# A change to a kernel

A Trainium2 kernel in raw Bass. Each change is traced through the code before it is run; then its result is given, and at the end why.

## The inputs

From the reference program:

~~~python
D_MODEL = 1024
BATCH = 1
SEQ = 256
DEPTH = 1
CHUNK = 128
N_SGU_GROUPS = 8
SGU_WIDTH = D_MODEL
SGU_GROUP_DIM = SGU_WIDTH // N_SGU_GROUPS
N_HEADS = 8
HEAD_DIM = 128
ATTN_WIDTH = N_HEADS * HEAD_DIM
Q_BLOCK = 128
D_FF = -(-8 * D_MODEL // (3 * 256)) * 256
EPS = 1e-6
_IN_SIZES = (SGU_WIDTH, SGU_WIDTH, ATTN_WIDTH, ATTN_WIDTH, ATTN_WIDTH, D_MODEL, D_MODEL, N_HEADS)
IN_WIDTH = sum(_IN_SIZES)
IN_SPLITS = tuple(int(s) for s in np.cumsum(_IN_SIZES)[:-1])
GRID_W = 64
N_MEM = 256
HEAD_DIM_2 = 64
MIX_WIDTH = D_MODEL
POOL_WIDTH = MIX_WIDTH // 4
POOL_WINDOWS = (2, 4, 8, 16)
POOL_GROUP = POOL_WIDTH // len(POOL_WINDOWS)
MLSTM_WIDTH = MIX_WIDTH // 4
MLSTM_HEADS = MLSTM_WIDTH // HEAD_DIM_2
MLSTM_CHUNK = 128
MLSTM_CONV = 5
ATTN_Q_WIDTH = MIX_WIDTH // 2
ATTN_Q_HEADS = ATTN_Q_WIDTH // HEAD_DIM_2
ATTN_KV_HEADS = ATTN_Q_HEADS // 4
ATTN_KV_WIDTH = ATTN_KV_HEADS * HEAD_DIM_2
ROPE_THETA = 10000.0
IN_COLS = sum(IN_SPLITS_2)
CA_HEADS = 4
N_EXPERTS = 16
def setup_inputs(seed=0):
    out = dict(first_inputs(seed))
    for name, value in second_inputs(seed + 1).items():
        if name != "x":
            out[name + "_2"] = value
    return out
def setup_inputs(seed=0):
    import zlib
    import numpy as np
    out = dict(_drawn_inputs(seed))
    spreads = {}
    factors = {'norm_mix_g_2': 2.904,
     'pool_scale_2': 4.181,
     'mlstm_norm_g_2': 6.765,
     'q_norm_g_2': 8.0,
     'k_norm_g_2': 8.0,
     'norm_mem_g_2': 8.0,
     'norm_ffn_g_2': 3.372}
    for name, (base, spread) in spreads.items():
        noise = np.random.default_rng([zlib.crc32(name.encode()), seed]).standard_normal(out[name].shape)
        drawn = base * np.exp(spread * noise) if base else spread * noise
        out[name] = jnp.asarray(drawn.astype(out[name].dtype))
    for name, factor in factors.items():
        out[name] = (out[name] * factor).astype(out[name].dtype)
    return out
~~~

## The kernel

This version passes the check below. Parts that the changes do not touch are left out, as marked.

~~~python
from contextlib import ExitStack
import numpy as np
import concourse.bass as bass
from concourse import mybir
F32 = mybir.dt.float32
F32R = mybir.dt.float32r
ALU = mybir.AluOpType
ACT = mybir.ActivationFunctionType
AX = mybir.AxisListType
P = 128
TOK, D = 256, 1024
TT = TOK // P
KT = D // P
NC = 512
# ... lines 15 to 17 left out
DFF = 2816
FFT = DFF // P
GU = 256
N_GU = DFF // GU
# ... lines 22 to 26 left out
NE, CAP, EFF = 16, 32, 2048
SLOT = 4096
HALF = SLOT // 2
# ... lines 30 to 32 left out
GU_SLOTS = D // P
DN_SLOTS = EFF // NC
E_SLOTS = GU_SLOTS + DN_SLOTS
BODY = 2
# ... lines 37 to 42 left out
ROW = {}
for _n, _k in VECS:
    ROW[_n] = sum(k for _, k in VECS[:len(ROW)])
# ... lines 46 to 61 left out
def constants():
# ... lines 63 to 69 left out
    for row in (0, LO_ROW):
# ... lines 71 to 87 left out
    for g, w in enumerate(POOL_WINDOWS):
        lo, hi = np.clip(t - w // 2, 0, TOK), np.clip(t + w // 2, 0, TOK)
# ... lines 90 to 92 left out
def build(nc, A, out):
    ctx = ExitStack()
    with ctx:
        def sb(name, width, dt=F32, parts=P):
            return ctx.enter_context(nc.sbuf_tensor(name, [parts, width], dt))
        sems = {}
        def sig(name):
            if name not in sems:
                sems[name] = ctx.enter_context(nc.semaphore(name))
            return sems[name]
# ... lines 103 to 115 left out
        junkA = sb("junkA", NC)
        off, arena_width = {}, 0
        as_f32r = {}
        with ExitStack() as parts:
            for region, width, dt in (("ring", SLOTS * SLOT, F32), ("split", 4 * HALF, F32R), ("big", 3 * TT * D, F32R),
                                      ("hT", 2 * KT * TOK, F32R), ("aux", FFT * TOK, F32R), ("tail", 512, F32),
# ... lines 122 to 124 left out
                                      ("xn", TT * D, F32R), ("vs", TT * D, F32R)):
                as_f32r[region] = parts.enter_context(nc.sbuf_tensor(f"{region}_r", [P, width], dt))
# ... lines 127 to 129 left out
        arena = sb("arena", arena_width)
        def at(region, width):
            return arena[:, off[region]:off[region] + width]
        round_r, c_pair, m_pair, gates_r = (as_f32r[region] for region in ("round", "c_pair", "m_pair", "gates"))
        gain2, wf, wg2, brow = (at(region, width) for region, width in
                                (("gain2", D), ("wf", KT * H1), ("wg2", KT * 16), ("brow", NBROW)))
        xn_b, vs_b = at("xn", TT * D), at("vs", TT * D)
        ring = at("ring", SLOTS * SLOT)
        big = at("big", 3 * TT * D)
        hT_b = at("hT", KT * TOK)
        aux = at("aux", H1 * 3 * P)
        ya_b = at("ya", TT * D)
# ... lines 142 to 148 stand in the diff
        for i in range(2):
            o = i * KT * (H1 + 16)
            WF.append(gates_r[:, o:o + KT * H1])
            WG.append(gates_r[:, o + KT * H1:o + KT * (H1 + 16)])
        W_HI, W_LO = ([as_f32r["split"][:, (2 * i + b) * HALF:(2 * i + b + 1) * HALF] for b in range(2)] for i in range(2))
        YA = ya_b.rearrange("p (t n) -> p t n", t=TT)
        VS = vs_b[:, :].rearrange("p (t n) -> p t n", t=TT)
# ... lines 156 to 163 left out
        assert off["tail"] + 512 == (X_SLOTS + 1) * SLOT == off["round"] and arena_width >= (X_SLOTS + EXTRA) * SLOT
# ... lines 165 to 191 left out
        OCS = [as_f32r["vs"][:, :].rearrange("p (h b n) -> p h b n", h=4, b=2)[:, :, b, :] for b in range(2)]
        SQ4 = [sb_b[:, 0:D], junkA[:, :], vs_b[:, 0:NC]]
# ... lines 194 to 196 left out
        KTt = big[:, 2048:4096].rearrange("p (h n) -> p h n", h=H1)
        VA = big[:, 4096:6144].rearrange("p (t n) -> p t n", t=TT)
        PB = aux.rearrange("p (h n) -> p h n", h=H1)
        PTb = xn_b[:, 0:1536].rearrange("p (h n) -> p h n", h=4)
        VROWS = aux[0:NROW, 0:P]
        ROUND_IN = big[:, 2048:2048 + NROUND]
# ... lines 203 to 208 stand in the diff
        GS = vs_b[:, 1024:2048].rearrange("p (t n) -> p t n", t=TT)
        XC = x_res[:, 0:256].rearrange("p (k n) -> p k n", k=KT)
        GSC = x_res[:, 256:512].rearrange("p (t r n) -> p t r n", t=TT, r=4)
        GC = x_res[:, 512:768].rearrange("p (t n) -> p t n", t=TT)
        SL = x_res[:, 768:1280]
        HE = x_res[:, 1280:1792]
        HTE = vs_b[:, 0:512].rearrange("p (c n) -> p c n", c=4)
        DN = vs_b[:, 512:1024]
        TKW = vs_b[0:NE, 1280:1536]
# ... lines 218 to 230 left out
        RS = st[:, 304:324]
# ... lines 232 to 244 left out
        psA = ctx.enter_context(nc.psum_tensor("psA", [P, 4, NC], F32))
        psB = ctx.enter_context(nc.psum_tensor("psB", [P, 4, NC], F32))
        ML_PRODUCT = (psB[:, 0, :], psB[:, 3, :])
        ML_SPREAD = (psB[:, 1:3, :], psA[:, 2:4, :])
        plan = []
        where = {}
        pieces = {}
# ... lines 252 to 256 left out
        def add(name, parts, halves=None):
# ... lines 258 to 271 left out
        def add_cols(name, w, c0, n=NC, halves=None):
            src = k_major(w)
# ... lines 274 to 276 left out
        def add_rows(name, w, k0, nk, halves=None):
            src = k_major(w)
# ... lines 279 to 329 left out
        def after_slot(eng, name):
            if name in pieces:
                eng.wait_ge(sig("piece_used"), pieces[name][-1][0] + 1)
            else:
                eng.wait_ge(sig("slot_used"), X_SLOTS + plain_no[name] + 1)
        TURNS = ("n1", "mg", "n2", "n3", "n4", "n5")
# ... lines 336 to 338 left out
        ROOTS = dict(n1=(R1, VV[:, 0:2], power[:, 0:2]), ln=MEAN, post1=MEAN, n2=MEAN, post2=MEAN, n3=MEAN,
# ... lines 340 to 343 left out
        SPLIT_TURNS, TILE_TURNS = TURNS[0:5], TURNS[5:6]
# ... lines 345 to 354 left out
        def lo_signal(n):
            first, last = pieces["mqk"][0][0], pieces["mqk"][-1][0]
            if first <= n <= last:
                return sig("lo2_ready"), n - first + 1
            return sig("lo_ready"), n + 1 - (last + 1 - first) * (n > last)
# ... lines 360 to 365 left out
        def _(sp):
# ... lines 367 to 372 left out
            def load(i):
                if i >= SLOTS:
                    last = names[i - SLOTS]
                    if last in pieces:
                        sp.wait_ge(*lo_signal(pieces[last][-1][0]))
                    else:
                        after_slot(sp, last)
                for b, (dst, src) in enumerate(plan[i]):
                    sp.dma_start(dst, src).then_inc(sig("first_half_loaded") if i + b == 0 else loaded_sem(i), 16)
# ... lines 382 to 389 left out
            def expert_load(n, e=None):
                q, j = divmod(n, E_SLOTS)
                if j < GU_SLOTS:
                    w = A["expert_w_gu_2"][0].rearrange("e k n -> (e k) n")
                    row = pair_count(e, BODY * D, q * D + j * P)
                else:
                    w = A["expert_w_down_2"][0].rearrange("e (r k) n -> (e r) (k n)", k=4)
                    row = pair_count(e, BODY * EFF // 4, q * EFF // 4 + (j - GU_SLOTS) * P)
                src = w[row:row + P, :] if type(row) is int else w[bass.ds(row, P), :]
                if is_end(n, e):
                    s = x_slot[x_place(n, False)[0]]
                    sp.dma_start(s[:, 0:HALF], src[:, 0:HALF]).then_inc(sig("extra_loaded"), 16)
                    sp.dma_start(s[:, HALF:SLOT], src[:, HALF:SLOT]).then_inc(expert_signal(n, False), 16)
                    return
                sp.dma_start(x_slot[x_place(n, e is None)[0]], src).then_inc(expert_signal(n, e is None), 16)
# ... lines 405 to 410 left out
            sp.wait_ge(*lo_signal(pieces["wq"][-1][0]))
# ... lines 412 to 417 left out
            sp.wait_ge(*lo_signal(pieces["wo"][-1][0]))
# ... lines 419 to 442 left out
        def _(pe):
            used = [0]
# ... lines 445 to 461 left out
            def passes(name, b, xs, tag=None, count=True):
                n, view = pieces[name][b]
                shape = dict(k=view.shape[1])
                if count and b == 0:
                    assert where[name] == used[0], name
                    used[0] += 1
                for j in range(3):
                    if j != 1:
                        pe.wait_ge(*(lo_signal(n) if j == 2 else (sig("hi_ready"), n + 1)))
                    w = (W_LO if j == 2 else W_HI)[n % 2].rearrange("p (k n) -> p k n", **shape)
                    def wait_x(k, j=j):
                        if tag and j < 2:
                            pe.wait_ge(sig(("xh_ready", "xl_ready")[j]), SPLIT_TURNS.index(tag) * 4 + k // 2 + 1)
                    yield j, xs[1 if j == 1 else 0], w, wait_x
            def tok_major_split(pair, name, tag=None, rows=(0, 1)):
                h = KT // 2
                for b in rows:
                    for j, x, w, wait_x in passes(name, b, HTS, tag):
# ... lines 480 to 485 left out
                    ins.then_inc(sig("piece_used"), 1)
            def feat_major_split(pair, name, tag=None, rows=(0, 1), feats=(0, 1)):
                for b in rows:
                    for f in feats:
                        for j, x, w, wait_x in passes(name, b, HTS, tag if f == 0 else None, count=(f == 0)):
                            for k in range(KT):
                                wait_x(k)
                                ins = pe.matmul(psA[:, 2 * pair + b, f * TOK:(f + 1) * TOK], w[:, k, f * P:(f + 1) * P], x[:, k, :],
# ... lines 494 to 499 stand in the diff
            def gate_product(parts, n, ps, tag=None):
                for j, (wi, xi) in enumerate(((0, 0), (1, 0), (0, 1))):
                    for k in range(KT):
                        if tag and j != 1:
                            pe.wait_ge(sig(("xh_ready", "xl_ready")[xi]), SPLIT_TURNS.index(tag) * 4 + k // 2 + 1)
                        ins = pe.matmul(ps[0:n, 0, 0:TOK], parts[wi][:, k * n:(k + 1) * n], HTS[xi][:, k, :],
                                        start=(j == 0 and k == 0), stop=(j == 2 and k == KT - 1))
                return ins
            def transposes(tag, src, made=None, tiles=range(KT)):
                for t in range(TT):
                    if tag == "n1":
                        pe.wait_ge(sig(f"x{t}_loaded"), 16)
                    elif made is None:
                        pe.wait_ge(sig("rows_normed"), NORMS.index(tag) * TT + t + 1)
                    else:
                        pe.wait_ge(sig(made[0]), made[1])
                    for k in tiles:
                        ins = pe.transpose(psB[:, k // 2, (k % 2) * TOK + t * P:(k % 2) * TOK + (t + 1) * P],
                                           src[:, t, k * P:(k + 1) * P], ident)
                        if t == TT - 1 and k % 2 == 1:
                            ins.then_inc(sig("turned"), 1)
            def turn_tile(tag, ps, t, x_ready):
                for k in range(KT):
                    pe.wait_ge(sig(x_ready), 2 * t + k // (KT // 2) + 1)
                    ins = pe.transpose(ps[:, k // 2, (k % 2) * TOK + t * P:(k % 2) * TOK + (t + 1) * P],
# ... lines 525 to 531 left out
            keep_warm(psA[:, 1, :], 2, X[:, 0, 0:NC])
# ... lines 533 to 621 left out
            for f in range(CA_H):
                if f == 2:
                    pe.wait_ge(sig("x1_ready"), 1)
                if f == CA_H - 1:
                    pe.wait_ge(sig("mk_ready"), 1)
                    transposes("n2", XN)
                for k in range(KT):
                    ins = pe.matmul((psB[:, 2, :], psA[:, 3, :])[f // 2][:, (f % 2) * TOK:(f % 2 + 1) * TOK], w[:, k, f * P:(f + 1) * P],
                                    MEMT[:, k, :], start=(k == 0), stop=(k == KT - 1))
                if f == 1:
                    ins.then_inc(sig("mk_mm"), 1)
            done(ins)
            for c in range(N_GU):
                if c == 1:
# ... lines 636 to 642 stand in the diff
                    ks = range(i + 2 * b, i + 2 * b + 2)
                    pe.wait_ge(sig("hf_ready"), ks[-1] // 2 + 1)
                    for j, x, w, _ in passes(name, b, HFS):
                        for k in ks:
                            for t in range(TT):
                                for c in range(2):
                                    ins = pe.matmul(psB[:, 2 * c + t, :], x[:, k, t * P:(t + 1) * P], w[:, k - ks[0], c * NC:(c + 1) * NC],
                                                    start=(k == 0 and j == 0), stop=(k == FFT - 1 and j == 2))
                    ins.then_inc(sig("piece_used"), 1)
            pe.wait_ge(sig("hf_ready"), N_GU)
# ... lines 653 to 663 left out
            feat_major_split(1, "mqk", rows=(0,), feats=(0,))
# ... lines 665 to 668 left out
            feat_major_split(1, "mqk", rows=(0,), feats=(1,))
            feat_major_split(1, "mqk", rows=(1,))
# ... lines 671 to 691 left out
            def ml_scores(h):
                ps, products = ML_SPREAD[h % 2], ML_PRODUCT[h % 2]
# ... lines 694 to 828 left out
                        turn_tile("n4", psB, c, "x3_ready")
# ... lines 830 to 834 left out
            def residual_sum(c, t, half):
                sl = slice(half * TOK, (half + 1) * TOK)
                return pe.matmul(psA[:, 2 * c + t, sl], ident, X[:, t, c * NC + sl.start:c * NC + sl.stop], start=(half == 0), stop=(half == 1),
                                 skip_group_check=True)
            def queries(f):
                for j, x, w, wait_x in passes("wq", f // 2, HT4, "n4" if f == 0 else None, count=(f % 2 == 0)):
# ... lines 841 to 844 left out
                ins.then_inc(sig("qc_mm" if f % 2 == 0 else "piece_used"), 1)
# ... lines 846 to 868 left out
            def ca_out(h):
                n = pieces["wo"][h // 2][0]
                w_hi, w_lo = ((W_HI, W_LO)[i][n % 2].rearrange("p (k n) -> p k n", k=2) for i in range(2))
                if h % 2 == 0:
# ... lines 873 to 876 left out
                    pe.wait_ge(sig("hi_ready"), n + 1)
                    pe.wait_ge(*lo_signal(n))
# ... lines 879 to 889 left out
                if h % 2 == 1:
                    ins.then_inc(sig("piece_used"), 1)
# ... lines 892 to 957 left out
            pe.wait_ge(sig("rows_normed"), NORMS.index("n5") * TT + TT)
# ... lines 959 to 961 left out
            def expert_pair(e=None):
                for q in range(BODY):
# ... lines 964 to 1005 left out
                    for j in range(DN_SLOTS):
                        if end and j > 0:
                            keep_warm(psB[:, 3, :], 2)
                        for c2 in range(2):
                            if c2 == 0 or end and j == DN_SLOTS - 1:
                                w = expert_slot(GU_SLOTS + j, c2 if end and j == DN_SLOTS - 1 else None)
                            for n in range(2):
                                for r in range(2):
                                    c = 2 * c2 + r
                                    g = 2 * n + r
                                    ins = pe.matmul(psB[32 * g:32 * g + 32, 2, :], HTE[:, c, 32 * j:32 * j + 32],
                                                    w[:, c * D + n * NC:c * D + (n + 1) * NC],
                                                    start=(j == 0 and c2 == 0), stop=(j == DN_SLOTS - 1 and c2 == 1),
                                                    skip_group_check=True)
                        ins.then_inc(sig("slot_used"), 1)
                    pe.wait_ge(sig("e_dn"), pair_count(e, BODY, q + 1))
                    for n, t in LAST_SUMS:
                        pe.matmul(psA[:, 2 * n + t, :], GC[64 * n:64 * n + 64, t, :], DN[64 * n:64 * n + 64, :],
                                  start=False, stop=True, skip_group_check=True).then_inc(sig("sums"), 1)
# ... lines 1025 to 1029 left out
        def _(act):
            a = nc.scalar
            def tile_copies(tag, t, dst):
                for b in range(0, 4, 2):
                    act.wait_ge(sig("turned"), turn_no(tag, max(b, 2 - 2 * t), t))
                    a.copy(dst[:, 2 * b:2 * b + 2, t * P:(t + 1) * P],
                           turned_last(t, b).rearrange("p (k n) -> p k n", k=2)).then_inc(sig("hT_act"), 1)
            SQ5 = [XN[:, 0, :], XN[:, 1, 0:NC], XN[:, 1, NC:D]]
            def stream_square(x_ready, i, junk):
                t, c0, n = ((0, 0, D), (1, 0, NC), (1, NC, NC))[i]
                act.wait_ge(sig(x_ready), i + 2)
                a.activation(junk[i], X[:, t, c0:c0 + n], ACT.Square, accum_out=SS[:, i:i + 1]).then_inc(sig("squares"), 1)
            def split_hi(name, b=None):
                for n, view in pieces[name] if b is None else pieces[name][b:b + 1]:
                    i = where[name]
                    if n == 0:
                        act.wait_ge(sig("first_half_loaded"), 16)
                    else:
                        act.wait_ge(loaded_sem(i), loaded_no(i))
                    if n >= 2:
                        act.wait_ge(sig("piece_used"), n - 1)
                    a.copy(W_HI[n % 2].rearrange("p (k n) -> p k n", k=view.shape[1]), view).then_inc(sig("hi_ready"), 1)
            def operand_hi(tag, row=None, banks=range(4)):
                for b in banks:
                    act.wait_ge(sig("turned"), turn_no(tag, b))
                    for k in (2 * b, 2 * b + 1):
                        src = psB[:, b, (k % 2) * TOK:(k % 2 + 1) * TOK]
                        scale = 1.0 if row is None else cols[:, row + k:row + k + 1]
                        ins = a.activation(HTS[0][:, k, :], src, ACT.Copy, scale=scale)
                    ins.then_inc(sig("xh_ready"), 1)
            def square(tag, src):
                ins = a.activation(XN[:, 0, :], src, ACT.Square, accum_out=SS[:, 0:1])
                ins.then_inc(sig("squares"), 1)
            act.wait_ge(sig("x0_loaded"), 16)
            square("n1", X[:, 0, :])
            act.wait_ge(sig("cols_ready"), 1)
            operand_hi("n1", ROW["mix_pre_g"], banks=(0, 1))
            split_hi("vs0", 0)
            operand_hi("n1", ROW["mix_pre_g"], banks=(2, 3))
            split_hi("vs0", 1)
            def from_pair(c, name, dst, func, signal):
                after_slot(act, f"{name}{c}")
                for t in range(TT):
                    ins = a.activation(dst[:, t, c * NC:(c + 1) * NC], psA[:, 2 * c + t, :], func, scale=R1[:, t:t + 1])
                ins.then_inc(sig(signal), 1)
            split_hi("vs1")
            act.wait_ge(sig("root_ready"), 1)
            from_pair(0, "vs", VS, ACT.Gelu_apprx_tanh, "vs_gelu")
            split_hi("u0")
            from_pair(1, "vs", VS, ACT.Gelu_apprx_tanh, "vs_gelu")
            act.wait_ge(sig("rounded_loaded"), 16)
            a.copy(round_r[:, 0:NROUND], ROUND_IN)
            a.copy(R("ident"), ident).then_inc(sig("consts_rounded"), 1)
            act.wait_ge(sig("z1_ready"), 1)
            ze, zl = (xn_b[0:H1, i * TOK:(i + 1) * TOK] for i in (1, 2))
            a.activation(ze, ze, ACT.Exp, scale=-1.0).then_inc(sig("z1_exp"), 1)
            act.wait_ge(sig("z1_exp"), 1)
            a.activation(zl, ze, ACT.Ln, bias=1.0).then_inc(sig("z1_ln"), 1)
            split_hi("u1")
            from_pair(0, "u", YA, ACT.Gelu_apprx_tanh, "u_gelu")
            split_hi("ga0")
            from_pair(1, "u", YA, ACT.Gelu_apprx_tanh, "u_gelu")
            split_hi("ga1")
            from_pair(0, "ga", SG, ACT.Sigmoid, "ga_sig")
            split_hi("q0")
            from_pair(1, "ga", SG, ACT.Sigmoid, "ga_sig")
            split_hi("q1")
            split_hi("k0")
            split_hi("k1")
# ... lines 1099 to 1108 left out
            def turned1(grp):
                act.wait_ge(sig("pt1_tr"), grp + 1)
                a.copy(PTb[:, :, :], psB[:, :, 0:3 * P]).then_inc(sig("pt1_ready"), 1)
            exp1(0)
            split_hi("va1")
            exp1(1)
            split_hi("gb0")
            turned1(0)
            split_hi("gb1")
            act.wait_ge(sig("yag_ready"), 2)
            from_pair(0, "gb", SG, ACT.Sigmoid, "gb_sig")
            split_hi("wout0")
            act.wait_ge(sig("pv1_mm"), 1)
            turned1(1)
            operand_hi("mg", banks=(0, 1))
            from_pair(1, "gb", SG, ACT.Sigmoid, "gb_sig")
            operand_hi("mg", banks=(2, 3))
            split_hi("wout1")
            def post_squares(c):
                after_slot(act, f"wout{c}")
                for t in range(TT):
                    ins = a.activation(junkA[:, :], psA[:, 2 * c + t, :], ACT.Square, accum_out=SS[:, 2 * c + t:2 * c + t + 1])
# ... lines 1131 to 1133 left out
            split_hi("gu0", 0)
            post_squares(1)
            split_hi("gu0", 1)
            def keep_keys(i, ps):
                a.copy(KmT[:, 2 * i:2 * i + 2, :], ps.rearrange("p (f n) -> p f n", f=2)).then_inc(sig("mk_ready"), 1)
            act.wait_ge(sig("x1_ready"), 1)
            square("n2", X[:, 0, :])
            act.wait_ge(sig("mk_mm"), 1)
            act.wait_ge(sig("yb_ready"), 2)
            keep_keys(0, psB[:, 2, :])
            operand_hi("n2", ROW["ffn_pre_g"])
# ... lines 1145 to 1155 stand in the diff
            for i in range(4):
                a.activation(junkA[:, :], psB[:, i, :], ACT.Square, accum_out=SS[:, i:i + 1]).then_inc(sig("post_squares"), 1)
                act.wait_ge(sig("post_squares"), 4 + i + 1)
            act.wait_ge(sig("x2_ready"), 1)
            square("n3", X[:, 0, :])
            split_hi("mqk")
            operand_hi("n3", ROW["norm_mix_g_2"])
            after_slot(act, "wkv1")
            a.copy(Vm, psA[:, 2:4, :]).then_inc(sig("mvm_ready"), 1)
            act.wait_ge(sig("gate_mm"), 1)
            a.copy(GT, psA[0:16, 0, 0:TOK]).then_inc(sig("gates_copied"), 1)
            def taps(b):
                act.wait_ge(sig("piece_used"), pieces["mqk"][b][0] + 1)
                act.wait_ge(sig("cq_zero"), 1)
                a.copy(CQ[:, 2 * b:2 * b + 2, 2:2 + TOK], psA[:, 2 + b, :].rearrange("p (f n) -> p f n", f=2)).then_inc(sig("mqk_ready"), 1)
                act.wait_ge(sig("mqk_ready"), b + 1)
                for c in (2 * b, 2 * b + 1):
                    r = ROW["mlstm_conv_w_2"] + c
                    ins = a.activation(QM[:, c, :], CQ[:, c, 0:TOK], ACT.Copy, scale=cols[:, r:r + 1])
# ... lines 1175 to 1177 left out
            a.activation(ZE[:, :], ZE[:, :], ACT.Exp, scale=-1.0).then_inc(sig("z2_exp"), 1)
            act.wait_ge(sig("z2_exp"), 1)
            a.activation(ZL[:, :], ZE[:, :], ACT.Ln, bias=1.0).then_inc(sig("z2_ln"), 1)
            split_hi("mvo", 0)
            taps(1)
            split_hi("mvo", 1)
            act.wait_ge(sig("conv_done"), 1)
            for c in range(2):
                a.activation(QM[:, c, :], QM[:, c, :], ACT.Silu)
            split_hi("aq", 0)
            act.wait_ge(sig("conv_done"), 2)
            for c in range(2, 4):
                a.activation(QM[:, c, :], QM[:, c, :], ACT.Silu).then_inc(sig("qm_ready"), 1)
            act.wait_ge(sig("tk8_ready"), 1)
            for d in range(2):
                src = TK8[:, (4 + 2 * d) * 8:(6 + 2 * d) * 8].rearrange("p (t h) -> p t h", t=TT)
# ... lines 1194 to 1197 left out
            a.copy(OG, psA[:, 0:2, 256:512]).then_inc(sig("mvo_ready"), 1)
            def ml_exp(h):
                ps = ML_SPREAD[h % 2]
# ... lines 1201 to 1224 left out
            a.copy(QK[:, :, AT_H:AT_H + AT_KV, :], psA[:, 2:4, 0:P].rearrange("p t (h d) -> p t h d", d=AT_D)).then_inc(sig("akvup_ready"), 1)
            a.copy(UP, psA[:, 2:4, 2 * P:4 * P]).then_inc(sig("akvup_ready"), 1)
            a.copy(AV, psA[:, 2:4, P:2 * P]).then_inc(sig("akvup_ready"), 1)
# ... lines 1228 to 1234 left out
            a.copy(KT2, psB[:, 2, 0:TOK]).then_inc(sig("qk2_ready"), 1)
            act.wait_ge(sig("pool_mm"), 2)
            for i in range(2):
                r = ROW["pool_scale_2"] + i
                ins = a.activation(YT[:, i, :], psA[:, 1, i * TOK:(i + 1) * TOK], ACT.Copy, scale=cols[:, r:r + 1])
            ins.then_inc(sig("yt_ready"), 1)
            def at_exp(i):
                for g in range(AT_KV):
# ... lines 1243 to 1246 left out
                    for t in range(TT):
                        c = 8 * t + h
                        ins = a.activation(P2[:, 2 * (i % 2) + g, t, :], psB[:, g, t * TOK:(t + 1) * TOK], ACT.Exp,
                                           bias=NM[:, c:c + 1], scale=RS[:, 10 * t + h:10 * t + h + 1], accum_out=LS[:, c:c + 1])
                    ins.then_inc(sig("p2_exp"), 1)
            def at_turned(i):
                for g in range(AT_KV):
# ... lines 1254 to 1256 left out
                    a.copy(PT2[:, g, :, :], psB[:, 2 + g, :].rearrange("p (k q) -> p k q", k=2)).then_inc(sig("pt2_ready"), 1)
            def at_out(i):
                act.wait_ge(sig("pv2_mm"), i + 1)
                a.copy(YT[:, 4 + i, :], psB[:, 2, 0:TOK]).then_inc(sig("yt_ready"), 1)
# ... lines 1261 to 1267 left out
            at_turned(2)
            at_exp(3)
            at_out(2)
            at_turned(3)
            act.wait_ge(sig("ym_tr"), 1)
            a.copy(YT[:, 2:4, :], psB[:, 0, :].rearrange("p (f n) -> p f n", f=2)).then_inc(sig("yt_ready"), 1)
            split_hi("wq")
            at_out(3)
            stream_square("x3_ready", 0, SQ4)
            stream_square("x3_ready", 1, SQ4)
            operand_hi("n4", ROW["norm_mem_g_2"])
            stream_square("x3_ready", 2, SQ4)
            def ca_queries(f):
                if f % 2 == 0:
                    act.wait_ge(sig("qc_mm"), f // 2 + 1)
                else:
                    act.wait_ge(sig("piece_used"), pieces["wq"][f // 2][0] + 1)
                a.copy(QC[:, f, :], psA[:, f, 0:TOK]).then_inc(sig("qc_ready"), 1)
            def ca_exp(h):
                act.wait_ge(sig("nm3_ready"), h + 1)
                for t in range(TT):
                    c = 8 * t + h
                    ins = a.activation(P3[:, h, t, :], psB[:, h, t * TOK:(t + 1) * TOK], ACT.Exp,
                                       bias=NM[:, c:c + 1], scale=RS[:, t:t + 1], accum_out=LS[:, c:c + 1])
                ins.then_inc(sig("p3_exp"), 1)
            def ca_turned(h):
                act.wait_ge(sig("pt3_tr"), h + 1)
                a.copy(PT3[:, h, :, :], psA[:, 2 + h % 2, :].rearrange("p (k q) -> p k q", k=2)).then_inc(sig("pt3_ready"), 1)
            def ca_out(h):
                act.wait_ge(sig("pv3_mm"), h + 1)
                a.copy(OCS[0][:, h, :], psA[:, h % 2, 0:TOK]).then_inc(sig("oc_ready"), 1)
            ca_queries(0)
            ca_queries(1)
# ... lines 1301 to 1308 stand in the diff
            ca_out(0)
            ca_exp(3)
            ca_turned(2)
            ca_out(1)
            split_hi("wo", 1)
            ca_turned(3)
# ... lines 1315 to 1322 left out
            for t in range(TT):
                ins = a.activation(AFF[:, t, :], psB[:, 2, t * NE:(t + 1) * NE], ACT.Exp, bias=T_a[:, t:t + 1], scale=RR[:, t:t + 1],
                                   accum_out=T_b[:, t:t + 1])
            ins.then_inc(sig("aff_exp"), 1)
            for t in range(TT):
                a.activation(XN[:, t, :], X[:, t, :], ACT.Copy, scale=RR[:, t:t + 1]).then_inc(sig("rows_normed"), 1)
            def expert_pair(e=None):
                for q in range(BODY):
                    act.wait_ge(sig("slot_used"), pair_count(e, B_SLOTS, N_PLAIN + q * E_SLOTS + GU_SLOTS))
                    a.activation(SL, psB[:, 0, :], ACT.Silu).then_inc(sig("e_sl"), 1)
                    act.wait_ge(sig("e_he_tr"), pair_count(e, BODY, q + 1))
                    a.copy(HTE, psB[:, 3, :].rearrange("p (c n) -> p c n", c=4)).then_inc(sig("e_hte"), 1)
# ... lines 1335 to 1338 left out
            for i, (c, t) in enumerate(LAST_SUMS):
                act.wait_ge(sig("sums"), 4 * NE - 3 + i + 1)
                a.activation(junkA[:, :], psA[:, 2 * c + t, :], ACT.Square, accum_out=SS[:, i:i + 1]).then_inc(sig("post_squares"), 1)
                act.wait_ge(sig("post_squares"), 8 + i + 1)
            act.wait_ge(sig("root_ready"), list(ROOTS).index("last0") + 1)
            act.wait_ge(sig("y0_gained"), 2)
            for c in range(2):
                y = XN[:, 0, c * NC:(c + 1) * NC]
                a.activation(y, y, ACT.Copy, scale=RR[:, 0:1]).then_inc(sig("y0_ready"), 1)
        @block.gpsimd
        def _(pool):
            def root(name):
                dst, src, half = ROOTS[name]
                pool.wait_ge(sig("mean_ready"), list(ROOTS).index(name) + 1)
                nc.gpsimd.tensor_tensor(dst, src, half, ALU.pow).then_inc(sig("root_ready"), 1)
# ... lines 1354 to 1375 left out
            def split_lo(name, b=None):
                for n, view in pieces[name] if b is None else pieces[name][b:b + 1]:
                    shape = dict(k=view.shape[1])
                    pool.wait_ge(sig("hi_ready"), n + 1)
                    nc.gpsimd.tensor_tensor(W_LO[n % 2].rearrange("p (k n) -> p k n", **shape), view,
                                            W_HI[n % 2].bitcast(F32).rearrange("p (k n) -> p k n", **shape), ALU.subtract).then_inc(lo_signal(n)[0], 1)
            root("post2")
            root("n3")
            split_lo("mqk")
            for name in ("q2", "k2", "ml", "n4"):
# ... lines 1386 to 1390 left out
        def _(dve):
            v = nc.vector
            chain = [0]
            def link(ins):
                chain[0] += 1
                ins.then_inc(sig("dve_chain"), 1)
                dve.wait_ge(sig("dve_chain"), chain[0])
            def root(ins, name):
                ins.then_inc(sig("mean_ready"), 1)
                dve.wait_ge(sig("root_ready"), list(ROOTS).index(name) + 1)
            def norm_rows(tag):
                link(v.tensor_tensor_reduce(XN[:, 1, :], X[:, 1, :], X[:, 1, :], 1.0, 0.0, ALU.mult, ALU.add, SS[:, 1:2]))
                dve.wait_ge(sig("squares"), NORMS.index(tag) + 1)
                root(v.tensor_scalar(VV[:, 0:2], SS[:, 0:2], 1.0 / D, EPS, ALU.mult, ALU.add), tag)
                for t in range(TT):
                    v.tensor_scalar(XN[:, t, :], X[:, t, :], RR[:, t:t + 1], None, ALU.mult).then_inc(sig("rows_normed"), 1)
            def split_lo(name, b=None):
                for n, view in pieces[name] if b is None else pieces[name][b:b + 1]:
                    shape = dict(k=view.shape[1])
                    dve.wait_ge(sig("hi_ready"), n + 1)
                    v.tensor_tensor(W_LO[n % 2].rearrange("p (k n) -> p k n", **shape), view,
                                    W_HI[n % 2].bitcast(F32).rearrange("p (k n) -> p k n", **shape), ALU.subtract).then_inc(sig("lo_ready"), 1)
            def operand_lo(tag, row=None, banks=range(4), dst=HTS):
                for b in banks:
                    dve.wait_ge(sig("xh_ready"), SPLIT_TURNS.index(tag) * 4 + b + 1)
                    for k in (2 * b, 2 * b + 1):
                        src = psB[:, b, (k % 2) * TOK:(k % 2 + 1) * TOK]
                        hi = HTS[0][:, k, :].bitcast(F32)
                        if row is None:
                            ins = v.tensor_tensor(dst[1][:, k, :], src, hi, ALU.subtract)
                        else:
                            ins = v.scalar_tensor_tensor(dst[1][:, k, :], src, cols[:, row + k:row + k + 1], hi, ALU.mult, ALU.subtract)
                    ins.then_inc(sig("xl_ready"), 1)
            def post_norm(n, ps, g, halves, loaded, done_name):
                dve.wait_ge(sig("gain_loaded"), 16 * loaded)
                for c in range(2):
                    after_slot(dve, halves[c])
                    for t in range(TT):
                        dve.wait_ge(sig("post_squares"), 4 * (n - 1) + 2 * c + t + 1)
                        ins = v.tensor_tensor(XN[:, t, c * NC:(c + 1) * NC], ps[:, 2 * c + t, :], g[:, c * NC:(c + 1) * NC], ALU.mult)
                link(v.tensor_tensor(VV[:, 0:2], SS[:, 0:2], SS[:, 2:4], ALU.add))
                root(v.tensor_scalar(VV[:, 0:2], VV[:, 0:2], 1.0 / D, EPS, ALU.mult, ALU.add), f"post{n}")
                for t in range(TT):
                    ins = v.scalar_tensor_tensor(X[:, t, :], XN[:, t, :], RR[:, t:t + 1], X[:, t, :], ALU.mult, ALU.add)
# ... lines 1435 to 1443 left out
            link(v.tensor_tensor_reduce(XN[:, 1, :], X[:, 1, :], X[:, 1, :], 1.0, 0.0, ALU.mult, ALU.add, SS[:, 1:2]))
            dve.wait_ge(sig("squares"), 1)
            v.tensor_scalar(VV[:, 0:2], SS[:, 0:2], 1.0 / D, EPS, ALU.mult, ALU.add).then_inc(sig("mean_ready"), 1)
            operand_lo("n1", ROW["mix_pre_g"], banks=(0, 1))
            split_lo("vs0", 0)
            operand_lo("n1", ROW["mix_pre_g"], banks=(2, 3))
            split_lo("vs0", 1)
# ... lines 1451 to 1453 left out
            split_lo("vs1")
# ... lines 1455 to 1522 left out
            def copy_va(c):
                after_slot(dve, f"va{c}")
                for t in range(TT):
                    ins = v.tensor_scalar(VA[:, t, c * NC:(c + 1) * NC], psA[:, 2 * c + t, :], R1[:, t:t + 1], None, ALU.mult)
                ins.then_inc(sig("va_ready"), 1)
            def gated(grp):
# ... lines 1529 to 1537 left out
                sl = slice(grp * NC, (grp + 1) * NC)
                v.tensor_tensor(YA[:, :, sl], YA[:, :, sl], SG[:, :, sl], ALU.add).then_inc(sig("yb_ready"), 1)
            copy_k(0)
            split_lo("va0")
            copy_k(1)
            max1(0)
            split_lo("va1")
            copy_va(0)
            max1(1)
            split_lo("gb0")
# ... lines 1548 to 1550 left out
            split_lo("gb1")
            gated(0)
            split_lo("wout0")
            operand_lo("mg", banks=(0, 1))
            gated(1)
            operand_lo("mg", banks=(2, 3))
            split_lo("wout1")
            split_lo("gu0", 0)
            post_norm(1, psA, gain2, ("wout0", "wout1"), 2, "x1_ready")
            norm_rows("n2")
# ... lines 1561 to 1573 stand in the diff
            norm_rows("n3")
            operand_lo("n3", ROW["norm_mix_g_2"])
            w = WR[:, :, 0:NE]
            g = cols[:, ROW["norm_ffn_g_2"]:ROW["norm_ffn_g_2"] + KT]
            v.tensor_tensor(w, w, g.rearrange("p (k a) -> p k a", a=1).to_broadcast([P, KT, NE]), ALU.mult).then_inc(sig("wr_ready"), 1)
            dve.wait_ge(sig("hf_ready"), N_GU)
# ... lines 1580 to 1584 left out
            link(v.tensor_tensor(gz, psB[:, 1, 0:32].rearrange("p (t h) -> p t h", t=TT),
                                 gb_bc.rearrange("p (a h) -> p a h", a=1).to_broadcast([P, TT, 16]), ALU.add))
# ... lines 1587 to 1589 left out
            for d in range(2):
                h4 = slice(4 * d, 4 * d + 4)
# ... lines 1592 to 1595 left out
            def conv(b):
                dve.wait_ge(sig("first_tap"), b + 1)
                for j in range(1, CONV):
                    for c in (2 * b, 2 * b + 1):
                        r = ROW["mlstm_conv_w_2"] + j * 4 + c
                        ins = v.scalar_tensor_tensor(QM[:, c, :], CQ[:, c, j:j + TOK], cols[:, r:r + 1], QM[:, c, :], ALU.mult, ALU.add)
# ... lines 1602 to 1605 left out
            split_lo("mvo", 0)
# ... lines 1607 to 1621 left out
            def ml_decay(h):
                products = ML_PRODUCT[h % 2]
                for d in range(2):
# ... lines 1625 to 1627 left out
                    if d == 0:
                        pieces = ((0, 0, TOK), (TOK, TOK + P, P))
                    else:
                        pieces = ((0, 0, P), (P, TOK, TOK))
# ... lines 1632 to 1668 left out
            v.tensor_scalar(VV_T[:, :, 0:AT_H], VV_T[:, :, 0:AT_H], 1.0 / AT_D, EPS, ALU.mult, ALU.add).then_inc(sig("mean_ready"), 1)
# ... lines 1670 to 1678 left out
            dve.wait_ge(sig("root_ready"), list(ROOTS).index("q2") + 1)
# ... lines 1680 to 1690 left out
            v.tensor_scalar(VV_T[:, :, AT_H:10], VV_T[:, :, AT_H:10], 1.0 / AT_D, EPS, ALU.mult, ALU.add).then_inc(sig("mean_ready"), 1)
# ... lines 1692 to 1696 left out
            dve.wait_ge(sig("root_ready"), list(ROOTS).index("k2") + 1)
# ... lines 1698 to 1702 left out
            def row_max(name, h, bank):
# ... lines 1704 to 1706 left out
                scale = RS.rearrange("p (t h) -> p t h", t=TT)[:, :, h] if name == "s2" else RS[:, 0:2]
                v.tensor_tensor(nm, mx, scale, ALU.mult).then_inc(sig("nm2_ready" if name == "s2" else "nm3_ready"), 1)
# ... lines 1709 to 1718 left out
            def ml_out(step):
# ... lines 1720 to 1737 left out
                elif step == 3:
                    link(v.tensor_reduce(MLV[:, 0:8], sq, AX.X, ALU.add))
                    v.tensor_scalar(MLV[:, 0:8], MLV[:, 0:8], 1.0 / ML_D, EPS, ALU.mult, ALU.add).then_inc(sig("mean_ready"), 1)
                elif step == 4:
                    dve.wait_ge(sig("root_ready"), list(ROOTS).index("ml") + 1)
# ... lines 1743 to 1754 left out
            split_lo("wq")
            def tile_copies(tag, t, dst):
                for b in range(1, 4, 2):
                    dve.wait_ge(sig("turned"), turn_no(tag, max(b, 3 - 2 * t), t))
                    v.tensor_copy(dst[:, 2 * b:2 * b + 2, t * P:(t + 1) * P],
                                  turned_last(t, b).rearrange("p (k n) -> p k n", k=2)).then_inc(sig("hT_dve"), 1)
            def residual_root(tag):
                dve.wait_ge(sig("squares"), 3 + 3 * (tag == "n5") + 3)
                link(v.tensor_tensor(SS[:, 1:2], SS[:, 1:2], SS[:, 2:3], ALU.add))
                root(v.tensor_scalar(VV[:, 0:2], SS[:, 0:2], 1.0 / D, EPS, ALU.mult, ALU.add), tag)
            for t in range(TT):
                for c in range(2):
                    if t == 0:
                        dve.wait_ge(sig("tile_mm"), c + 1)
                    else:
                        after_slot(dve, f"wout2{c}")
                    sl = slice(c * NC, (c + 1) * NC)
                    v.tensor_tensor(X[:, t, sl], X[:, t, sl], psA[:, 2 * c + t, :], ALU.add).then_inc(sig("x3_ready"), 1)
            operand_lo("n4", ROW["norm_mem_g_2"], dst=HT4)
            residual_root("n4")
            link(v.tensor_scalar(RS[:, 0:2], RR[:, 0:2], P ** -0.5, None, ALU.mult))
            def ca_max(h):
                dve.wait_ge(sig("s3_mm"), h + 1)
                row_max("s3", h, h)
            def ca_norm(h):
                over_sum("p3", h, h + 1, P3[:, h])
            def ca_rest(h):
                dve.wait_ge(sig("oc_ready"), h + 1)
# ... lines 1783 to 1790 stand in the diff
            ca_norm(2)
            ca_rest(0)
            ca_norm(3)
            ca_rest(1)
            split_lo("wo", 1)
            ca_rest(2)
            ca_rest(3)
            for t in range(TT):
                for c in range(2):
                    if 2 * t + c < 3:
                        dve.wait_ge(sig("tile_mm"), 2 + 2 * t + c + 1)
                    else:
                        after_slot(dve, "wo")
                    sl = slice(c * NC, (c + 1) * NC)
                    v.tensor_tensor(X[:, t, sl], X[:, t, sl], psB[:, 2 * c + t, :], ALU.add).then_inc(sig("x4_ready"), 1)
# ... lines 1806 to 1817 left out
            src = psB[0:NE, 1, 0:TOK]
            for r in range(CAP // 8):
                link(v.max(M8[:, :], src))
                ins = v.match_replace(TKW, M8[:, :], src, -1.0)
                if r < CAP // 8 - 1:
                    link(ins)
                src = TKW
# ... lines 1825 to 1842 left out
            next_tokens(1, 3, slice(0, 2)).then_inc(sig("e_xc"), 1)
            next_tokens(2, 2, slice(2, 4)).then_inc(sig("e_xc"), 1)
            select(0, 1, 1, NE)
            select(1, 2, 1, NE).then_inc(sig("sel_ready"), 1)
            next_tokens(PARTS, 3, slice(4, KT)).then_inc(sig("e_xc"), 1)
# ... lines 1848 to 1874 left out
            for i, (c, t) in enumerate(LAST_SUMS):
                dve.wait_ge(sig("post_squares"), 8 + i + 1)
                if c == 1:
                    link(v.tensor_tensor(VV[:, t:t + 1], SS[:, i - 1:i], SS[:, i:i + 1], ALU.add))
                    v.tensor_scalar(VV[:, t:t + 1], VV[:, t:t + 1], 1.0 / D, EPS, ALU.mult, ALU.add).then_inc(sig("mean_ready"), 1)
# ... lines 1880 to 1884 left out
            dve.wait_ge(sig("root_ready"), list(ROOTS).index("last1") + 1)
# ... lines 1886 to 1912 left out
~~~

## The check

Each version is built for the chip and then run in the instruction-level simulator with its race detector on. The run must end, and the outputs must be finite and agree with the reference within bounds. A version can fail by a data race, a semaphore race, a deadlock, NaN or inf, wrong values, a read of memory that it has not written, or a refusal by the build. The simulator fills memory that was never written with NaN and refuses most reads of bytes that still belong to an earlier tile.

## Change 1, to the kernel above

~~~diff
--- before.py
+++ after.py
@@ -142,7 +142,8 @@
         X = x_res[:, :].rearrange("p (t n) -> p t n", t=TT)
         XN = xn_b[:, :].rearrange("p (t n) -> p t n", t=TT)
         HT = hT_b.rearrange("p (k n) -> p k n", k=KT)
-        HTS = [as_f32r["hT"][:, i * KT * TOK:(i + 1) * KT * TOK].rearrange("p (k n) -> p k n", k=KT) for i in range(2)]
+        HTW = as_f32r["hT"][:, :].rearrange("p (k n) -> p k n", k=KT)
+        HTS = [HTW[:, :, i * TOK:(i + 1) * TOK] for i in range(2)]
         HT4 = [HTS[0], as_f32r["xn"][:, :].rearrange("p (k n) -> p k n", k=KT)]
         HFS = [as_f32r[region][:, 0:FFT * TOK].rearrange("p (k n) -> p k n", k=FFT) for region in ("big", "aux")]
         WF, WG = [], []
@@ -203,6 +204,7 @@
         WS = big[:, 0:1024].rearrange("p (g s) -> p g s", g=H1)
         WT = big[:, 1024:2048].rearrange("p (g t) -> p g t", g=H1)
         MEMT = vs_b[:, :].rearrange("p (k n) -> p k n", k=KT)
+        UPS = junkA[:, :].rearrange("p (f n) -> p f n", f=2)
         SIL = sb_b[:, 0:1024].rearrange("p (b c n) -> p b c n", b=2, c=2)
         HT5 = sb_b[:, :].rearrange("p (k n) -> p k n", k=KT)
         SEL = sb_b[:, 0:TT * NE * CAP].rearrange("p (t n) -> p t n", t=TT)
@@ -494,6 +496,35 @@
                                                 start=(j == 0 and k == 0), stop=(j == 2 and k == KT - 1))
                         if f == 1:
                             ins.then_inc(sig("piece_used"), 1)
+            def feat_major_wide(ps, name, tag=None):
+                for b in range(2):
+                    n, view = pieces[name][b]
+                    if b == 0:
+                        assert where[name] == used[0], name
+                        used[0] += 1
+                    elif name == "gu0":
+                        pe.wait_ge(sig("mk_ready"), 2)
+                    hi, lo = (part[n % 2].rearrange("p (k n) -> p k n", k=KT) for part in (W_HI, W_LO))
+                    for f in range(2):
+                        dst = ps[:, 2 * b + f, :]
+                        fs = slice(f * P, (f + 1) * P)
+                        if f == 0:
+                            pe.wait_ge(sig("hi_ready"), n + 1)
+                        if tag and b == 0 and f == 0:
+                            for i, x_ready in enumerate(("xh_ready", "xl_ready")):
+                                for k in range(KT):
+                                    pe.wait_ge(sig(x_ready), SPLIT_TURNS.index(tag) * 4 + k // 2 + 1)
+                                    pe.matmul(dst[:, i * TOK:(i + 1) * TOK], hi[:, k, fs], HTS[i][:, k, :],
+                                              start=(i == 0 and k == 0), stop=False, skip_group_check=True)
+                        else:
+                            for k in range(KT):
+                                pe.matmul(dst, hi[:, k, fs], HTW[:, k, :], start=(k == 0), stop=False, skip_group_check=True)
+                        if f == 0:
+                            pe.wait_ge(*lo_signal(n))
+                        for k in range(KT):
+                            ins = pe.matmul(dst[:, 0:TOK], lo[:, k, fs], HTS[0][:, k, :], start=False, stop=(k == KT - 1),
+                                            skip_group_check=True)
+                    ins.then_inc(sig("piece_used"), 1)
             def keep_warm(spare, n, src=None):
                 for _ in range(n):
                     pe.matmul(spare, ident, C("le", spare.shape[1]) if src is None else src, start=True, stop=True)
@@ -636,7 +667,8 @@
                     pe.wait_ge(sig("mk_ready"), 2)
                 elif c > 1:
                     pe.wait_ge(sig("hf_ready"), c - 1)
-                feat_major_split(c % 2, f"gu{c}", tag="n2" if c == 0 else None)
+                feat_major_wide((psA, psB)[c % 2], f"gu{c}", tag="n2" if c == 0 else None)
+            pe.wait_ge(sig("hf_ready"), N_GU - 1)
             for i in range(0, FFT, 4):
                 name = f"down{i // 4}"
                 for b in range(len(pieces[name])):
@@ -1145,11 +1177,19 @@
             after_slot(act, "wkv0")
             keep_keys(1, psA[:, 3, :])
             for c in range(N_GU):
-                split_hi(f"gu{c + 1}" if c + 1 < N_GU else "down0")
-                after_slot(act, f"gu{c}")
+                ps, sil = (psA, psB)[c % 2], SIL[:, c % 2, :, :]
+                act.wait_ge(sig("piece_used"), pieces[f"gu{c}"][0][0] + 1)
                 if c >= 2:
                     act.wait_ge(sig("hf_ready"), c - 1)
-                a.activation(SIL[:, c % 2, :, :], psA[:, 2 * (c % 2), :].rearrange("p (f n) -> p f n", f=2), ACT.Silu).then_inc(sig("silu_ready"), 1)
+                a.copy(sil, ps[:, 0:2, TOK:NC]).then_inc(sig("silu_ready"), 1)
+                split_hi(f"gu{c + 1}" if c + 1 < N_GU else "down0", 0)
+                act.wait_ge(sig("gate_summed"), c + 1)
+                a.activation(sil, sil, ACT.Silu).then_inc(sig("silu_ready"), 1)
+                act.wait_ge(sig("piece_used"), pieces[f"gu{c}"][1][0] + 1)
+                if c >= 1:
+                    act.wait_ge(sig("hf_ready"), c)
+                a.copy(UPS, ps[:, 2:4, TOK:NC]).then_inc(sig("silu_ready"), 1)
+                split_hi(f"gu{c + 1}" if c + 1 < N_GU else "down0", 1)
             for i in range(4, FFT, 4):
                 split_hi(f"down{i // 4}")
             after_slot(act, DOWN_LAST)
@@ -1301,8 +1341,8 @@
             split_hi("wo", 0)
             ca_exp(0)
             ca_queries(2)
+            ca_exp(1)
             ca_queries(3)
-            ca_exp(1)
             ca_turned(0)
             ca_exp(2)
             ca_turned(1)
@@ -1561,13 +1601,17 @@
             split_lo("gu0", 1)
             operand_lo("n2", ROW["ffn_pre_g"])
             for c in range(N_GU):
-                split_lo(f"gu{c + 1}" if c + 1 < N_GU else "down0")
-                dve.wait_ge(sig("silu_ready"), c + 1)
-                hid = SIL[:, c % 2, :, :]
-                link(v.tensor_tensor(hid, hid, psA[:, 2 * (c % 2) + 1, :].rearrange("p (f n) -> p f n", f=2), ALU.mult))
+                ps, hid = (psA, psB)[c % 2], SIL[:, c % 2, :, :]
+                dve.wait_ge(sig("silu_ready"), 3 * c + 1)
+                v.tensor_tensor(hid, hid, ps[:, 0:2, 0:TOK], ALU.add).then_inc(sig("gate_summed"), 1)
+                split_lo(f"gu{c + 1}" if c + 1 < N_GU else "down0", 0)
+                dve.wait_ge(sig("silu_ready"), 3 * c + 3)
+                link(v.tensor_tensor(UPS, UPS, ps[:, 2:4, 0:TOK], ALU.add))
+                link(v.tensor_tensor(hid, hid, UPS, ALU.mult))
                 hi, lo = (part[:, 2 * c:2 * c + 2, :] for part in HFS)
                 link(v.tensor_copy(hi, hid))
                 v.tensor_tensor(lo, hid, hi.bitcast(F32), ALU.subtract).then_inc(sig("hf_ready"), 1)
+                split_lo(f"gu{c + 1}" if c + 1 < N_GU else "down0", 1)
             for i in range(4, FFT, 4):
                 split_lo(f"down{i // 4}")
             post_norm(2, psB, gain[:, 0:D], (DOWN_LAST, DOWN_LAST), 3, "x2_ready")
@@ -1783,8 +1827,8 @@
                 v.tensor_tensor(OCS[1][:, h, :], psA[:, h % 2, 0:TOK], OCS[0][:, h, :].bitcast(F32), ALU.subtract).then_inc(sig("ol_ready"), 1)
             ca_max(0)
             ca_norm(0)
+            ca_max(1)
             split_lo("wo", 0)
-            ca_max(1)
             ca_norm(1)
             ca_max(2)
             ca_max(3)
~~~

### Trace

1. Hunks in order.
- Layout: `HTW` views all of region "hT" as [P, 8, 512]. `HTS[i]` becomes columns i*256..i*256+255 of each k, where it was one contiguous half. `HT4[0]` follows.
- `UPS`: `junkA` (512 fp32) seen as [P, 2, 256].
- `feat_major_wide`: PE, four banks of `ps`; waits on `hi_ready`, `xh_ready`, `xl_ready`, `lo_signal`, `mk_ready`; increments `piece_used`.
- PE gu loop: `psA` on even c, `psB` on odd c, and a new wait `hf_ready >= N_GU - 1` before the down product.
- ACT gu loop: two copies and an in-place Silu, three `silu_ready` per c; `gate_summed` is new; the splits go piece by piece.
- ACT cross attention: `ca_exp(1)` before `ca_queries(3)`.
- DVE gu loop: sums of bank halves, `gate_summed`, piecewise `split_lo`.
- DVE cross attention: `ca_max(1)` before `split_lo("wo", 0)`.

2. Arithmetic of the wide product. Old: three passes hi·xh, hi·xl, lo·xh into one 256-column half per f. New: `HTW[:, k, :]` is 512 columns, xh then xl, so hi·xh lands in columns 0..255 and hi·xl in 256..511. lo·xh is added to `dst[:, 0:TOK]`. ACT copies columns 256..511 and DVE adds columns 0..255. The sum is the same three terms. Gate is piece b=0 in `ps[:, 0:2]`, up is b=1 in `ps[:, 2:4]`, with f as the middle index, matching `SIL[:, c % 2]` of shape [P, 2, 256]. A piece has k=8, n=256, so `fs` of 128 columns fits.

3. Are the accumulation bits right? Untagged: `start=(k == 0)` covers the full 512 columns. Tagged c=0, b=0, f=0: only i=0, k=0 has start, on columns 0..255; i=1, k=0 goes to columns 256..511 with start False. The Trainium skill's PSUM page states that a first matmul clears the bits of the whole 2 KiB bank, and that a matmul without the flag overwrites where the bit is clear. So columns 256..511 are overwritten, then accumulated. The upper half never sees stop=True; the same page says that flag has no observable effect. This closes.

4. Operands of the matmul: f32r on both sides, 512 moving columns, one 2 KiB bank out. DVE reads one PSUM input per instruction (`hid` or `UPS` is SBUF). PSUM reads of 256 fp32 per bank are aligned. Legal.

5. PSUM before c=0. Banks 0..3 of `psA` are read by `post_squares` and `post_norm(1)`; PE waits `x1_ready` at f == 2, and n2's transposes need `XN` normalised after that. `psA[:, 3, :]` holds keys until `keep_keys(1)`. Can gu0 overwrite them? b=0 uses banks 0 and 1; b=1 has `elif name == "gu0": pe.wait_ge(sig("mk_ready"), 2)`. ACT reaches `keep_keys(1)` before its loop, needing `wkv0`, which PE released in `done(ins)`. No cycle.

6. c=1 writes all of `psB`, which held n2's transposes and keys. c=0's tag loop waits `xl_ready` up to the fourth n2 bank, and each `xl_ready` follows the DVE read after ACT's `xh_ready`. The loop's `mk_ready >= 2` covers the keys. Closed.

7. Loop reuse. c=2 writes `psA` after `hf_ready >= 1`, meaning DVE iteration 0 ended; DVE had waited `silu_ready >= 3`, so ACT's reads ended too. c=10 uses `psA` after `hf_ready >= 9`, iteration 8. Down writes `psB`, last used by c=9: `hf_ready >= 10` means iterations 0..9 ended. c=10's `psA` is protected by `pe.wait_ge(sig("hf_ready"), N_GU)` after the down loop. Closed.

8. Bank conflicts inside an iteration. ACT reads banks 0, 1 after `piece_used` of piece 0, while PE fills banks 2, 3. DVE reads banks 0, 1 after `silu_ready >= 3c + 1`. ACT then reads banks 2, 3 after piece 1's `piece_used`, DVE after `3c + 3`. All ordered.

9. Semaphore counts. `silu_ready` rises three per c from one engine; the Trainium skill calls ACT's queue strict FIFO. c=0: 1, 2, 3; DVE waits 1 and 3. c=5: waits 16 and 18. c=10: waits 31 and 33. ACT cannot reach the 3c+4 increment without passing the earlier three. `gate_summed` waits 1..11 against one increment each. `hf_ready` still gets one per c.

10. Data hazards. SIL: the copy at c >= 2 waits `hf_ready >= c - 1`, so iteration c-2 has finished. The Silu reads `hid` after `gate_summed`; DVE's multiply follows `3c + 3`, past the Silu. UPS is a single buffer: the copy at c waits `hf_ready >= c`, so iteration c-1's reads ended. DVE's add and multiply are each under `link`. After the loop ACT writes `junkA` in squares; `after_slot(act, DOWN_LAST)` follows PE's `hf_ready` of 11. Closed.

11. Split buffers and cycles. With gu{c} pieces n, n+1, `split_hi(gu{c+1}, 0)` needs `piece_used >= n + 1`, already waited. The second split needs n + 2, also already waited. DVE's `split_lo(…, 0)` needs ACT's preceding split, issued before ACT waits `gate_summed`; DVE gives `gate_summed` before that split. DVE's second split follows `hf_ready`, and ACT's second split needs only piece 1. PE c=1 needs lo piece 0, then lo piece 1, both issued without waiting on c=1's product. At c=10 the names are down0's two pieces, in order; the later loop starts at i=4. `lo_ready` stays in piece order. No cycle.

12. Cross attention reorder. `ca_exp(1)` waits `nm3_ready >= 2`, from `ca_max(1)`, which needs `s3_mm >= 2`. Does that need `ca_queries(3)`? Query 1 is copied earlier and query 2 precedes `ca_exp(1)`. DVE's `ca_norm(0)` needs only `ca_exp(0)`, before both. The PE order of scores and queries is left out; only a score 1 held behind `qc_ready` of 4 would close a cycle, and no printed line shows one.

13. The layout change elsewhere. n1, mg, n2, n3 write both halves, so the footprint stays the whole region. At n4, `operand_hi` writes `HTS[0]` through `HT4`, now spread over bytes that were the second half. What lives there at that time? `P3`, `PT3` and `YT` are defined in omitted lines. `HT4[1]` using "xn" hints that the second half may have been occupied, but no printed line places a tensor there. `HT` is a plain view of the first half, with no printed reader. Printed users of `HTS` index `[:, k, :]` or token slices inside it, which the stride permits.

14. Weighing. The riskiest new access is odd-c `psB` against the n2 transposes and down sums, closed by `xl_ready` and by `pe.wait_ge(sig("hf_ready"), N_GU - 1)`. The single-buffered UPS is closed by `act.wait_ge(sig("hf_ready"), c)`. Remaining risk: the unseen placements near region "hT" at n4 and the unseen PE order in cross attention. The forecast is a pass.

Verdict before the run: it passes the check (chance of passing: 71 in 100).

### Result

The version failed with a data race.

~~~text
RaceCondition: Single-core race (core 0)
WRITE(hT_r) without proper synchronization with prior op WRITE(arena) that updates expert_loaded7 to 16, but this WRITE only waited on expert_loaded7 >= 0. The prior op is SDMA packets on HWDGE queue of SP (qSPDynamicHW) engines 0,1,2,3,4,5,6,7,8,9,10,11,12,13,14,15 (#93 on engine 0).
Prior Instruction I-185 :  SP DMACopy wait:S[pool_mm]>=1 out=[dt.float32@arena_set+28672:[[45136, 128], [1, 4096]]] in=[dt.float32@in_expert_w_gu_2_dram_set:[[4096, 128], [1, 4096]]] queue=qSPDynamicHW mode=Copy oob_is_err=True cce_op=AluOpType.bypass single_packet=False ant_dge_precooked=True  update:S[expert_loaded7]+=16
Current Instruction I-5419 : ACT Activation wait:S[turned]>=19 out=[dt.float32r@hT_r_set+2048:[[4096, 128], [1, 256]]] in=[dt.float32@psB_set+1024:[[2048, 128], [1, 256]], 0, dt.float32@cols_set+28:[[70, 128], [1, 1]], 0] func=ActivationFunctionType.Copy 
~~~

## Trying a fix

SP's expert load I-185 writes `arena` columns 28672..32767, slot 7 at `SLOT` 4096, once `pool_mm` reaches 1. ACT's I-5419 reads `psB` column 1024, bank 2, so b=2 and k=4 of `operand_hi("n4", ...)`. In the new `HTS[0]`, k=4 starts at 4*512 = 2048, the old boundary of the halves. Slot 7 likely starts exactly there. The old n4 high part ended at column 2047 and its low part went to "xn", leaving the second half free. `HT4 = [HTS[0], ...]` now inherits the 512-column stride. A repair can give n4 a compact high part in columns 0..2047, for ACT's write, DVE's `hi` read and PE's reads through `HT4`. Delaying the load would instead make a live operand share the slot. The wide layout stays for n1, mg, n2 and n3.

~~~diff
--- before.py
+++ after.py
@@ -145,5 +145,5 @@
         HTW = as_f32r["hT"][:, :].rearrange("p (k n) -> p k n", k=KT)
         HTS = [HTW[:, :, i * TOK:(i + 1) * TOK] for i in range(2)]
-        HT4 = [HTS[0], as_f32r["xn"][:, :].rearrange("p (k n) -> p k n", k=KT)]
+        HT4 = [as_f32r["hT"][:, 0:KT * TOK].rearrange("p (k n) -> p k n", k=KT), as_f32r["xn"][:, :].rearrange("p (k n) -> p k n", k=KT)]
         HFS = [as_f32r[region][:, 0:FFT * TOK].rearrange("p (k n) -> p k n", k=FFT) for region in ("big", "aux")]
         WF, WG = [], []
@@ -1082,5 +1082,5 @@
                         act.wait_ge(sig("piece_used"), n - 1)
                     a.copy(W_HI[n % 2].rearrange("p (k n) -> p k n", k=view.shape[1]), view).then_inc(sig("hi_ready"), 1)
-            def operand_hi(tag, row=None, banks=range(4)):
+            def operand_hi(tag, row=None, banks=range(4), dst=HTS):
                 for b in banks:
                     act.wait_ge(sig("turned"), turn_no(tag, b))
@@ -1088,5 +1088,5 @@
                         src = psB[:, b, (k % 2) * TOK:(k % 2 + 1) * TOK]
                         scale = 1.0 if row is None else cols[:, row + k:row + k + 1]
-                        ins = a.activation(HTS[0][:, k, :], src, ACT.Copy, scale=scale)
+                        ins = a.activation(dst[0][:, k, :], src, ACT.Copy, scale=scale)
                     ins.then_inc(sig("xh_ready"), 1)
             def square(tag, src):
@@ -1316,5 +1316,5 @@
             stream_square("x3_ready", 0, SQ4)
             stream_square("x3_ready", 1, SQ4)
-            operand_hi("n4", ROW["norm_mem_g_2"])
+            operand_hi("n4", ROW["norm_mem_g_2"], dst=HT4)
             stream_square("x3_ready", 2, SQ4)
             def ca_queries(f):
@@ -1456,5 +1456,5 @@
                     for k in (2 * b, 2 * b + 1):
                         src = psB[:, b, (k % 2) * TOK:(k % 2 + 1) * TOK]
-                        hi = HTS[0][:, k, :].bitcast(F32)
+                        hi = dst[0][:, k, :].bitcast(F32)
                         if row is None:
                             ins = v.tensor_tensor(dst[1][:, k, :], src, hi, ALU.subtract)
~~~

ACT writes, DVE subtracts and PE's `wq` passes now all use `HT4[0]` in columns 0..2047, so nothing of n4 touches the second half. The n3 products that read the interleaved layout likely end before `pool_mm`, as the pool input comes from them. No count or space changes. The message came before cross attention, so its reordered `ca_exp(1)` and `ca_max(1)` may still hide a fault against the left-out PE order; that is the main remaining risk. Chance of passing: 86 in 100.

The patched version passed the check.

The run confirms the cause and the forecast; the patched version was not run on a chip. The patch cures the fault by removing the overlap, and gives up the wide stride only at n4, where no wide product reads it. "Delaying the load would instead make a live operand share the slot" is too strong: a load held until PE's last `wq` read would not meet a live operand there, though it would be issued later and was not tried, and SP's left-out order would have to allow it. The slot's start and the n3 products' end were guesses at left-out lines, marked likely.

## Why change 1 failed

Code and message give the rule: two tensors share these bytes, so their writes race unless one is ordered after the other. Before the change no order was needed, since n4 wrote only the compact first half. Ordering ACT's write after the load would quiet the detector but not save the weights: whichever write lands second overwrites the other's data in that slot.

The trace in hindsight. Step 13 went wrong. It saw that `HTS[0]` was "now spread over bytes that were the second half" and asked what lives there, then closed with "no printed line places a tensor there", and step 14 forecast a pass. It also said that `operand_hi` writes "through `HT4`"; in the failing version it names `HTS[0]` directly, which is why the repair has to give it a `dst`.

The definition of `x_slot` is left out, but printed lines pointed to one. If the regions lie in the order listed, their widths put the upper half of hT at (SLOTS + 4) * `SLOT`, on a slot boundary. `assert off["tail"] + 512 == (X_SLOTS + 1) * SLOT == off["round"]` ties the expert slots to this arena, and `expert_load` writes whole `x_slot`s. `HT4` itself puts the n4 low part in "xn", a sign that hT's upper half is already given away by then. The claim that "the footprint stays the whole region" is true of n1, mg, n2 and n3, for which step 13 made it; at n4 the high part's extent grows from 2048 to 3840 elements.

Step 14 called the odd-c `psB` access the riskiest, although it is ordered, and kept the placement near hT at n4 only as a remaining risk. The cross-attention reorder left open in step 12 stands unchanged in the patched version.

To carry over. When a change interleaves two halves of a buffer, check each user that needs only one half: its extent now spans almost the whole region, so compare it with the memory that overlays the other half at that time.
